# A change to a kernel

A Trainium2 kernel in raw Bass. Each change is traced through the code before it is run; then its result is given, and at the end why.

## The inputs

From the reference program:

~~~python
D_MODEL = 1024
BATCH = 1
SEQ = 256
DEPTH = 2
SSD_HEADS = 16
SSD_HEAD_DIM = 64
SSD_WIDTH = SSD_HEADS * SSD_HEAD_DIM
SSD_GROUPS = 4
SSD_STATE = 128
CONV_K = 4
SSD_CHUNK = 128
CONV_DIM = SSD_WIDTH + 2 * SSD_GROUPS * SSD_STATE
ATT_HEADS = 16
ATT_HEAD_DIM = 64
ATT_WIDTH = ATT_HEADS * ATT_HEAD_DIM
ATT_BRANCHES = ((128, 1), (512, 4), (2048, 16))
BAND_BLOCK = 128
MIX_WIDTH = SSD_WIDTH + ATT_WIDTH
IN_PROJ = SSD_WIDTH + CONV_DIM + SSD_HEADS + 3 * ATT_WIDTH
D_FF = 2816
EPS = 1e-6
DEPTH_2 = 1
CONV_DIM_2 = 512
CONV_WIDTH = 31
GLA_HEADS = 4
GLA_DK = 128
GLA_DV = 256
GLA_LOWRANK = 16
GLA_TAU = 16.0
GLA_CHUNK = 64
QK_DIM = GLA_HEADS * GLA_DK
V_DIM = GLA_HEADS * GLA_DV
N_BRANCH = 2
N_GROUPS = 4
EXPERTS_PER_GROUP = 8
N_EXPERTS = N_GROUPS * EXPERTS_PER_GROUP
TOP_K = 2
D_EXPERT = 512
N_MOD = 6
IN_SIZES = (2 * CONV_DIM_2, QK_DIM, QK_DIM, V_DIM, V_DIM, GLA_LOWRANK, N_BRANCH * D_MODEL)
_drawn_inputs = setup_inputs
def setup_inputs(seed=0):
    out = dict(first_inputs(seed))
    for name, value in second_inputs(seed + 1).items():
        if name != "x":
            out[name + "_2"] = value
    return out
def setup_inputs(seed=0):
    import zlib
    import numpy as np
    out = dict(_drawn_inputs(seed))
    spreads = {}
    factors = {'ffn1_norm': 3.5,
     'd_skip': 5.963,
     'ssd_norm': 3.205,
     'q_norm': 8.0,
     'k_norm': 8.0,
     'ffn2_norm': 5.293,
     'b_ada_2': 4.612,
     'g_norm1_2': 6.376,
     'b_dw_2': 64.0,
     'g_conv_ln_2': 64.0,
     'b_conv_ln_2': 200.0,
     'b_conv_pw_2': 157.92,
     'w_a2_2': 3.524,
     'b_a2_2': 34.582,
     'g_gla_norm_2': 8.0,
     'g_norm2_2': 5.044,
     'b_router_g_2': 22.965,
     'b_router_e_2': 80.078}
    for name, (base, spread) in spreads.items():
        noise = np.random.default_rng([zlib.crc32(name.encode()), seed]).standard_normal(out[name].shape)
        drawn = base * np.exp(spread * noise) if base else spread * noise
        out[name] = __import__('jax').numpy.asarray(drawn.astype(out[name].dtype))
    for name, factor in factors.items():
        out[name] = (out[name] * factor).astype(out[name].dtype)
    return out
~~~

## The kernel

This version passes the check below. Parts that the changes do not touch are left out, as marked.

~~~python
import itertools
from contextlib import ExitStack
import concourse.bass as bass
from concourse import mybir
import numpy as np
F32 = mybir.dt.float32
F32R = mybir.dt.float32r
U32 = mybir.dt.uint32
ALU = mybir.AluOpType
ACT = mybir.ActivationFunctionType
AX_X = mybir.AxisListType.X
P = 128
SEQ = 256
NT = SEQ // P
D = 1024
KD = D // P
# ... lines 17 to 20 left out
HEADS = 16
HD = 64
GROUPS = 4
HPG = HEADS // GROUPS
CONV_K = 4
XBC = 2048
NX = XBC // P
BLK = 256
# ... lines 29 to 36 left out
C_FFN1, C_MIX, C_FFN2, C_CW, C_CB, C_SSD, C_QN, C_KN = 0, 8, 16, 24, 88, 104, 112, 113
N_COLA = 114
# ... lines 39 to 59 left out
K_ID, K_TRI, K_MASK, K_IOTA = 0, 128, 256, 640
# ... lines 61 to 102 left out
def two_blocks(nc, d, out):
    fills = []
    slots, rows_d = [], []
    for l in range(DEPTH):
        fills += [(("mod", 2), 1), (("mod", 3), 1)] * l + [(("norm", 3 * l), 4)]
        fills += [(("ffn", 2 * l), NF)] + [("params", 4)] * (not l)
        fills += [(("mod", 4 * l), 1)] * l + [(("norm", 3 * l + 1), 4)] + [(("mod", 4 * l), 1)] * (not l)
        fills += [(("xbc", l), 8), (("dt", l), 1), (("z", l, 0), 1), (("xt", l), 4), (("bt", l), 1),
                  (("z", l, 1), 1), (("z", l, 2), 1), (("acum", l), 1), (("z", l, 3), 1), (("cb", l), 2)]
# ... lines 112 to 118 stand in the diff
    U1 = 3 * DEPTH
    A1 = 4 * DEPTH
    fills += [(("mod", 6), 1), (("mod", 7), 1), (("norm", U1), 4), ("modt", 1), ("shift", 1), ("a1", 1), (("qk2", 0), 1), ("a2", 2)]
# ... lines 122 to 132 left out
    FILL, RING, ROWD = Order(fills), Order(slots), Order(rows_d)
    AF = attention_fills()
    ctx = ExitStack()
    with ctx:
# ... lines 137 to 142 left out
                nc.sbuf_tensor("arena", [P, ARENA], F32) as arena:
# ... lines 144 to 184 left out
        cola = sb("cola", [P, 2, N_COLA])
# ... lines 186 to 211 left out
        ss, std, rstd, half_rstd = stat[:, 0:2], stat[:, 2:4], stat[:, 4:6], stat[:, 6:8]
        eps = stat[:, 12:13]
        gate_s = part([2, SEQ])
        hid = part([2, SEQ])
        xsc = part([NT, D])
        yatt = xsc
        here = at[0]
        xraw = part([NX, SEQ + CONV_K - 1])
        after = at[0]
# ... lines 221 to 225 left out
        xc = part([NX, SEQ])
        keys2 = xc.rearrange("p (e k) s -> p e k s", e=2)
        after = at[0]
        at[0] = here
        xdec = part([D])
        prev = part([GROUPS, BLK])
# ... lines 232 to 235 left out
        qk = part([NT, 2 * D])
# ... lines 237 to 251 left out
        gs, gss, gsr = tiny(8), tiny(8), tiny(8)
# ... lines 253 to 340 left out
        ident = konst[:, K_ID:K_ID + P]
# ... lines 342 to 353 left out
        filled = sem("filled")
        drained = [sem(f"drained{b}") for b in range(4)]
        acc_free = sem("acc_free")
# ... lines 357 to 366 left out
        std_ready2 = sem("std_ready2")
# ... lines 368 to 377 left out
        sq_ready = sem("sq_ready")
# ... lines 379 to 382 left out
        qk_ready = sem("qk_ready")
# ... lines 384 to 452 left out
        def wait_filled(eng, m):
            eng.wait_ge(filled, fill_count(m))
# ... lines 455 to 457 left out
        def wait_drained(eng, m0, i=0, j=0):
            m = m0 + j
            eng.wait_ge(drained[m % 4], i + (m // 4 + 1))
        def bank_of(m):
            return misc[:, m % 4, :]
# ... lines 463 to 465 left out
        def block_part(n):
            return ring[:, n % SLOTS, :].rearrange("p (k f) -> p k f", k=KD)
# ... lines 468 to 474 stand in the diff
            return sum(1 for n0, uses in SPLIT for u in range(n0, n0 + uses) if u <= n and u % SLOTS == n % SLOTS)
        def wait_split(eng, sems, n0, i=0, j=0):
# ... lines 477 to 516 left out
        def wait_pair_filled(eng, i, k):
            eng.wait_ge(filled, i * FILLS + (FILLED0 + k))
# ... lines 519 to 642 left out
        def _(pe):
# ... lines 644 to 647 left out
            def claim_bank(m0, i=0, j=0):
                m = m0 + j
                if m >= 4 or not isinstance(i, int):
                    pe.wait_ge(drained[m % 4], i + m // 4)
                return bank_of(m)
# ... lines 653 to 655 left out
            def turn(m0, src, groups):
                for q in groups:
                    b = claim_bank(m0 + q)
                    for kk in range(2):
                        for t in range(NT):
                            k = 2 * q + kk
                            mm = pe.transpose(b[:, kk * SEQ + t * P:kk * SEQ + (t + 1) * P],
                                              src[:, t, k * P:(k + 1) * P], ident)
                    mm.then_inc(filled, 1)
# ... lines 665 to 675 left out
            def row_of_rstd(u):
                pe.wait_ge(rstd_ready, u + 1)
                for t in range(NT):
                    mm = pe.matmul(acc[:, 0, t * P:(t + 1) * P], rstd[:, t:t + 1].to_broadcast([P, P]), ident,
                                   start=True, stop=True, skip_group_check=True)
                mm.then_inc(row_done, 1)
# ... lines 682 to 686 left out
            def first_gate_up(m0, n0, u):
# ... lines 688 to 713 left out
                mm.then_inc(filled, 1)
            def gate_up(m0, n0, i, c):
# ... lines 716 to 724 left out
                mm.then_inc(filled, 1)
# ... lines 726 to 745 left out
            def ffn(f, a, u, pieces=()):
                m0, n0, d0 = FILL["ffn", f], RING["ffn", f], ROWD["ffn", f]
                first_gate_up(m0, n0, u)
                if a:
                    pe.wait_ge(acc_free, a)
# ... lines 751 to 786 left out
            def toks_out(m0, n0, i, j):
# ... lines 788 to 790 left out
                for t in range(NT):
                    for k in range(KD):
                        mm = pe.matmul(b[:, t * BLK:(t + 1) * BLK], xnT[:, k, t * P:(t + 1) * P], w[:, k, :],
                                       start=(k == 0), stop=(k == KD - 1))
                mm.then_inc(freed[(n0 + j) % SLOTS], 1)
            def toks_split(m, j):
# ... lines 797 to 799 left out
                bank = claim_bank(m)
                wh, wl = w2_high_home(b), low_part(n)
                for t in range(NT):
                    ts = slice(t * P, (t + 1) * P)
                    for k in range(KD):
# ... lines 805 to 811 stand in the diff
                for t in range(NT):
                    ts = slice(t * P, (t + 1) * P)
# ... lines 814 to 827 stand in the diff
                    b = claim_bank(FILL["xbc", l] + j)
                    wh, wl = high_w_part(j - 8), low_part(n0 + j)
                    if j == 7:
                        bd = claim_bank(FILL["dt", l])
                    for c in range(2):
                        cs = slice(c * P, (c + 1) * P)
                        for k in range(KD):
                            mm = three(b[:, c * SEQ:(c + 1) * SEQ], wh[:, k, cs], wl[:, k, cs], xh[:, k, :], xl[:, k, :],
                                       k == 0, k == KD - 1)
                            if j == 7:
# ... lines 838 to 843 stand in the diff
                for q in range(4):
                    t, half = divmod(q, 2)
                    b = claim_bank(FILL["xt", l] + q)
                    for c in range(4):
                        mm = pe.transpose(b[:, c * P:(c + 1) * P], xc[:, half * 4 + c, t * P:(t + 1) * P], ident)
                    mm.then_inc(filled, 1)
                pe.wait_ge(xc_ready, 4 * l + 3)
                b = claim_bank(FILL["bt", l])
                for g in range(GROUPS):
                    mm = pe.transpose(b[:, g * P:(g + 1) * P], xc[:, 8 + g, 0:P], ident)
                mm.then_inc(filled, 1)
# ... lines 855 to 860 left out
                pe.matmul(b[:, 32:48], ones[:, :], adt[:, 0:HEADS], start=True, stop=True).then_inc(filled, 1)
                project(l, FILL["z", l, 3], 3)
                pe.wait_ge(xc_ready, 4 * (l + 1))
                for c in range(NT):
# ... lines 865 to 868 left out
                    mm.then_inc(filled, 1)
# ... lines 870 to 878 left out
                for s in range(8):
# ... lines 880 to 887 left out
                    mm.then_inc(filled, 1)
# ... lines 889 to 893 left out
                project(l, FILL["v", l, 0], 12)
                y_diag(6)
                project(l, FILL["v", l, 1], 13)
                y_diag(7)
                wait_drained(pe, FILL["bt", l])
                for q in range(2):
                    b = claim_bank(FILL["state", l] + q)
                    for gg in range(2):
                        g = 2 * q + gg
# ... lines 903 to 918 stand in the diff
                n0 = RING["wout", l]
                def scores(h):
                    q, k = turned_q(h // 2), keys2[:, h % 2, h // 2, :]
                    b = claim_bank(m0 + AF["S", h])
                    pe.matmul(b[:, 0:P], q[:, 0:P], k[:, 0:P], start=True, stop=True)
                    pe.matmul(b[:, P:3 * P], q[:, P:SEQ], k, start=True, stop=True).then_inc(filled, 1)
                def turn_weights(h):
                    pe.wait_ge(p_exp, HEADS * l + h + 1)
                    b = claim_bank(m0 + AF["T", h])
                    for c in range(3):
                        mm = pe.transpose(b[:, c * P:(c + 1) * P], sp3[:, h % 3, c * P:(c + 1) * P], ident)
                    mm.then_inc(filled, 1)
# ... lines 931 to 942 left out
                def out_rows(k, halves=range(2)):
                    n = n0 + k // 2
                    wait_drained(pe, m0 + AF["Y", (k - KD) // 2] if k >= KD else FILL["yt", l] + k // 2)
# ... lines 946 to 951 left out
                    for c in halves:
                        cs = slice(c * 512, (c + 1) * 512)
                        for t in range(NT):
                            ts = slice(t * P, (t + 1) * P)
                            if k < PLAIN:
                                mm = pe.matmul(acc[:, t, cs], yT[:, k, ts], w[:, k % 2, cs], start=(k == 0), stop=False,
                                               skip_group_check=True)
                            else:
# ... lines 960 to 972 stand in the diff
                        scores(h)
                    if 2 <= h < HEADS + 2:
# ... lines 975 to 979 left out
                    if h == 0:
                        pe.wait_ge(acc_free, a)
# ... lines 982 to 993 left out
            def modulation(p):
# ... lines 995 to 998 left out
                mm.then_inc(filled, 1)
            def w_in2():
# ... lines 1001 to 1004 left out
                mm.then_inc(filled, 1)
                for j in range(4):
                    cols_split(FILL["qk2", j], j)
                    if j == 0:
                        wait_drained(pe, FILL["a1"])
                        for q in range(2):
# ... lines 1011 to 1015 left out
                            mm.then_inc(filled, 1)
# ... lines 1017 to 1035 left out
            def pairs(k):
# ... lines 1037 to 1041 left out
                for t in range(NT):
# ... lines 1043 to 1051 left out
                    mm.then_inc(filled, 1)
            def cross():
# ... lines 1054 to 1059 left out
                mm.then_inc(filled, 1)
            def attended():
# ... lines 1062 to 1067 left out
                for h in range(GH):
# ... lines 1069 to 1076 left out
                    mm.then_inc(filled, 1)
            def squares():
                for h in range(GH):
                    wait_drained(pe, FILL["o"] + h)
                for q in range(2):
# ... lines 1082 to 1086 left out
                    mm.then_inc(filled, 1)
            def moment(k, name, src):
# ... lines 1089 to 1092 left out
                mm.then_inc(filled, 1)
            def conv_branch():
                pe.wait_ge(zs_ready, 1)
                for j in range(2):
# ... lines 1097 to 1099 left out
                    for q in range(2):
# ... lines 1101 to 1106 left out
                        mm.then_inc(freed[n % SLOTS] if q else filled, 1)
# ... lines 1108 to 1374 left out
        def _(pool):
# ... lines 1376 to 1417 left out
            for p in range(PIECES):
                ada = adas[p % 2]
                for k in range(KD):
# ... lines 1421 to 1423 left out
                    if k == 0:
                        if p >= 2:
                            pool.wait_ge(filled, fill_count(FILL["mod", p - 2]))
# ... lines 1427 to 1449 left out
            pool.wait_ge(acc_free, A1 + 1)
# ... lines 1451 to 1453 left out
        def _(act):
            n = [0]
            def step(ins):
                n[0] += 1
                ins.then_inc(act_step, 1)
                return n[0]
# ... lines 1460 to 1462 left out
            act.dma_start(ident, d["consts"][:, K_ID:K_ID + P]).then_inc(ident_in, 16)
# ... lines 1464 to 1467 left out
            def norm(u, gain, dst=xnT, shift=None):
                root_table(u)
                act.wait_ge(x_ready, 2 * u)
                act.activation(xsc[:, 1, :], x[:, 1, :], ACT.Square, accum_out=ss[:, 1:2]).then_inc(act_step, 1)
# ... lines 1472 to 1474 left out
                act.activation(std, ss, ACT.Sqrt, scale=1.0 / D, bias=eps).then_inc(std_ready, 1)
                act.wait_ge(rstd_ready, u + 1)
                act.activation(xsc[:, 1, :], x[:, 1, :], ACT.Copy, scale=rstd[:, 1:2]).then_inc(xsc_ready, 1)
                if gain:
                    turned(FILL["norm", u], (0, 2), dst, 0, gain, shift)
            def rows_high(u, gain):
                for q in range(4):
                    wait_filled(act, FILL["norm", u] + q)
                    b = bank_of(FILL["norm", u] + q)
                    for kk in range(2):
                        k = 2 * q + kk
                        ins = act.mul(xh[:, k, :], b[:, kk * SEQ:(kk + 1) * SEQ], gain(k))
# ... lines 1487 to 1495 stand in the diff
                act.activation(stat[:, 18 + 4 * u:20 + 4 * u], konst[:, K_ID:K_ID + 2], after_it)
                if not u:
                    act.activation(cact[:, :], first[:, 1, :], ACT.Silu).then_inc(cact_ready, 1)
                act.wait_ge(row_done, u + 1)
                act.activation(row_rstd[:, :], acc[:, 0, 0:SEQ], ACT.Copy).then_inc(row_ready, 1)
            def high_block(n0, i, j):
                s = (n0 + j) % SLOTS
                act.wait_ge(loaded[s], i * LOAD + LOAD * ((n0 + j) // SLOTS + 1))
                act.activation(high_b[:, s, :], ring[:, s, :], ACT.Copy).then_inc(high_in[s], 1)
            def high_rows(d0, i, c):
                s = (d0 + c) % SLOTS
                act.wait_ge(loaded_d[s], i * LOAD + LOAD * ((d0 + c) // SLOTS + 1))
                act.activation(high_r[:, s, :], ring_d[:, s, :], ACT.Copy).then_inc(high_in_d[s], 1)
# ... lines 1509 to 1520 left out
            def gate(m0, i, j):
                act.wait_ge(filled, i * 4 + fill_count(m0 + j))
                act.activation(gate_s[:, (m0 + j) % 2, :], bank_of(m0 + j)[:, 0:SEQ], ACT.Silu).then_inc(gate_ready, 1)
            def ffn(f, u):
# ... lines 1525 to 1542 left out
                rms(u, ACT.Silu)
# ... lines 1544 to 1549 left out
                            high_block(n0, 0, 2 + g)
                with act.Fori(0, (NF - 2) // 4 - 1) as i:
                    four(i, 2, False)
# ... lines 1553 to 1568 stand in the diff
                    n = n0 + 8 + b
                    if b >= HIGH_W - X_SPLIT:
                        wait_slot_read(act, n - HIGH_W)
                    act.wait_ge(loaded[n % SLOTS], LOAD * (n // SLOTS + 1))
                    act.activation(high_w(b), ring[:, n % SLOTS, :], ACT.Copy).then_inc(high_in[n % SLOTS], 1)
                def conv_silu(q):
                    act.wait_ge(conv_done, NX * l + 4 * (q + 1))
                    act.activation(xc[:, 4 * q:4 * q + 4, :], xc[:, 4 * q:4 * q + 4, :], ACT.Silu).then_inc(xc_ready, 1)
                def block_out(m, b, dst, func=ACT.Copy):
                    wait_slot_read(act, n0 + 8 + b)
                    for t in range(NT):
                        ins = act.activation(dst[:, t, :], bank_of(m)[:, t * BLK:(t + 1) * BLK], func,
                                             scale=rstd[:, t:t + 1])
                    ins.then_inc(drained[m % 4], 1)
                def first_taps(q):
                    for j in range(2 * q, 2 * q + 2):
                        wait_drained(act, FILL["xbc", l] + j)
                    for ch in range(4 * q, 4 * q + 4):
                        at_ = C_CW + (CONV_K - 1) * NX + ch
                        ins = act.activation(xc[:, ch, :], xraw[:, ch, CONV_K - 1:], ACT.Identity,
                                             scale=cola[:, l, at_:at_ + 1], bias=cola[:, l, C_CB + ch:C_CB + ch + 1])
# ... lines 1590 to 1630 left out
                act.activation(dl, de, ACT.Ln, bias=1.0).then_inc(dl_ready, 1)
# ... lines 1632 to 1636 left out
                act.activation(ex, nac, ACT.Exp, scale=-1.0).then_inc(decay_ready, 1)
                for s in range(8):
                    high_w_block(s + 7)
                    block_out(FILL["qk", l, s], 4 + s, qk[:, :, s * BLK:(s + 1) * BLK])
                    act.wait_ge(seg_ready, 8 * l + s + 1)
                    for r in range(HPG):
                        col = s // GROUPS * HEADS + s % GROUPS * HPG + r
                        ins = act.activation(seg[:, s % 2, r * P:(r + 1) * P], seg[:, s % 2, r * P:(r + 1) * P], ACT.Exp,
                                             bias=nac[:, col:col + 1], scale=-1.0)
                    ins.then_inc(seg_exp, 1)
                for j in range(4):
# ... lines 1648 to 1665 stand in the diff
                        act.activation(rqs, rq, ACT.Sqrt).then_inc(std_ready2, 1)
                    if j == 1:
                        for q in range(2):
                            m = FILL["state", l] + q
# ... lines 1670 to 1684 stand in the diff
                        ins = act.mul(keys2[hs, e, 2 * q:2 * q + 2, :],
                                      bank_of(m)[hs, :].rearrange("p (a b) -> p a b", a=2), cola[hs, l, C_KN:C_KN + 1])
                    ins.then_inc(drained[m % 4], 1)
            def out_high_piece(l, k):
                r = k // 2
                n = RING["wout", l] + r
                if k % 2 == 0:
                    act.wait_ge(loaded[n % SLOTS], LOAD * (n // SLOTS + 1))
                    if r == 4:
                        act.wait_ge(sq_ready, 2 * l + 2)
                    else:
                        wait_slot_read(act, RING["win", l] + 8 + {2: 13, 3: 15}[r] if r < 4 else RING["wout", l] + r - 3)
                act.activation(out_high(k), rows_part(n)[:, k % 2, :], ACT.Copy).then_inc(out_high_in, 1)
            def attention(l):
                m0 = FILL["att", l]
                scale = HD ** -0.5
                def values_turned(q):
                    m = m0 + AF["Y", q]
                    wait_filled(act, m)
                    act.activation(xl[:, 2 * q:2 * q + 2, :], bank_of(m).rearrange("p (a b) -> p a b", a=2),
                                   ACT.Copy).then_inc(y_high, 1)
                for h in range(HEADS + 2):
                    if h < HEADS:
                        act.wait_ge(smax_ready, HEADS * l + h + 1)
                        act.activation(sp3[:, h % 3, 0:P], sp3[:, h % 3, 0:P], ACT.Exp,
                                       bias=nmx[:, 2 * h:2 * h + 1], scale=scale, accum_out=den[:, 2 * h:2 * h + 1])
                        act.activation(sp3[:, h % 3, P:3 * P], sp3[:, h % 3, P:3 * P], ACT.Exp,
                                       bias=nmx[:, 2 * h + 1:2 * h + 2], scale=scale,
                                       accum_out=den[:, 2 * h + 1:2 * h + 2]).then_inc(p_exp, 1)
                    if h >= 2:
# ... lines 1715 to 1719 left out
                        act.activation(pT[:, hh % 2, :], bank_of(m)[:, 0:3 * P], ACT.Copy).then_inc(pt_ready, 1)
# ... lines 1721 to 1729 left out
            def decay_exp(s):
                act.wait_ge(lev_ready, s + 1)
                act.activation(lev_e[:, s % 2, :], lev_e[:, s % 2, :], ACT.Exp, scale=1.0 / TAU).then_inc(lev_exp, 1)
            def w_in2():
                m, n0 = FILL["a1"], RING["win2"]
                wait_filled(act, m)
                act.activation(a1T[0:RANK, :], bank_of(m)[0:RANK, 0:SEQ], ACT.Copy).then_inc(drained[m % 4], 1)
# ... lines 1737 to 1753 left out
                act.activation(u2h, xnT[:, :, :], ACT.Copy).then_inc(u2_high, 1)
# ... lines 1755 to 1761 left out
                act.activation(lev_e[:, 0, :], lev_e[:, 0, :], ACT.Ln, bias=1.0).then_inc(gl_log, 1)
# ... lines 1763 to 1784 left out
                for h in range(GH):
# ... lines 1786 to 1788 left out
                    act.activation(oT[:, 2 * h:2 * h + 2, :], bank_of(m).rearrange("p (a b) -> p a b", a=2),
                                   ACT.Copy).then_inc(drained[m % 4], 1)
# ... lines 1791 to 1796 left out
                act.activation(rgs, rg, ACT.Sqrt).then_inc(std2, 1)
                for j in range(8):
# ... lines 1799 to 1801 left out
                    if j == 4:
                        act.wait_ge(var2, 2)
                        act.activation(mean, mean, ACT.Sqrt).then_inc(std2, 1)
                    if j == 6:
                        act.wait_ge(zn_ready, 1)
                        for c in range(NC2):
                            ins = act.activation(zc[:, c, :], zc[:, c, :], ACT.Silu,
                                                 scale=colb[:, B_LG + c:B_LG + c + 1],
                                                 bias=colb[:, B_LB + c:B_LB + c + 1])
# ... lines 1811 to 1813 left out
                act.activation(u2h, oT, ACT.Copy).then_inc(u2_high, 1)
                for b in range(21, 29):
                    high(b)
            def gathered_experts():
                def high(i, half, x):
# ... lines 1819 to 1821 left out
                    act.activation(high_b[:, s, :], ring[:, s, :], ACT.Copy).then_inc(high_in[s], 1)
# ... lines 1823 to 1975 left out
            for t in range(NT):
# ... lines 1977 to 1979 left out
                act.activation(std[:, t:t + 1], ss[:, t:t + 1], ACT.Sqrt, scale=1.0 / D, bias=eps).then_inc(std_ready, 1)
# ... lines 1981 to 1985 left out
        def _(dve):
            n = [0]
            def step(ins):
                n[0] += 1
                ins.then_inc(dve_step, 1)
                return n[0]
            def after_step(s):
                dve.wait_ge(dve_step, s)
            def link(ins):
                after_step(step(ins))
# ... lines 1996 to 2007 left out
            def rms(u):
                dve.wait_ge(std_ready, u + 1)
                link(dve.reciprocal(rstd, std))
                dve.nop().then_inc(rstd_ready, 1)
            def inverse_rms(u):
                dve.tensor_scalar(ss, ss, 1.0 / D, EPS, ALU.mult, ALU.add).then_inc(var_ready, 1)
                rms(u)
            def norm(u, gain, shift=None):
                dve.tensor_tensor_reduce(xsc[:, 0, :], x[:, 0, :], x[:, 0, :], 1.0, 0.0, ALU.mult, ALU.add,
                                         ss[:, 0:1]).then_inc(var_ready, 1)
# ... lines 2018 to 2020 left out
                dve.tensor_scalar(xsc[:, 0, :], x[:, 0, :], rstd[:, 0:1], None, ALU.mult).then_inc(xsc_ready, 1)
                if gain:
                    turned(FILL["norm", u], (1, 3), xnT, 0, gain, shift)
            def rows_low(u, gain):
# ... lines 2025 to 2029 left out
                for q in range(4):
                    dve.wait_ge(xh_ready, 4 * (u - u // 3) + q + 1 if u % 3 == 0 else 4 * (u - u // 3 - 1) + q + 1)
                    b = bank_of(m0 + q)
                    for kk in range(2):
                        k = 2 * q + kk
                        ins = dve.scalar_tensor_tensor(out=xl[:, k, :], in0=b[:, kk * SEQ:(kk + 1) * SEQ],
# ... lines 2036 to 2061 left out
            def ffn(f, u, pieces=()):
# ... lines 2063 to 2066 left out
                def chunk(i, j, more_):
# ... lines 2068 to 2070 left out
                    dve.wait_ge(filled, i * 4 + fill_count(m0 + j))
# ... lines 2072 to 2092 left out
            def add_x(u, factor, wait_last, between=()):
                for c in range(2):
# ... lines 2095 to 2101 left out
                    for t in range(NT):
                        s = step(dve.scalar_tensor_tensor(out=x[:, t, cs], in0=acc[:, t, cs], scalar=factor(t),
                                                          in1=x[:, t, cs], op0=ALU.mult, op1=ALU.add))
                    after_step(s)
                    dve.nop().then_inc(x_ready, 1)
                dve.nop().then_inc(acc_free, 1)
            def heads_of(ap, n):
# ... lines 2109 to 2127 stand in the diff
                    dve.tensor_tensor(xraw[:, 2 * j:2 * j + 2, CONV_K - 1:],
                                      bank_of(m).rearrange("p (a b) -> p a b", a=2),
                                      row_rstd[:, :].unsqueeze(1).to_broadcast([P, 2, SEQ]), ALU.mult)\
                        .then_inc(drained[m % 4], 1)
                def convolve(q):
# ... lines 2133 to 2136 left out
                    for k in range(CONV_K - 1):
                        for ch in range(4 * q, 4 * q + 4):
                            if k:
                                after_step(last[ch])
                            ins = dve.scalar_tensor_tensor(out=xc[:, ch, :], in0=xraw[:, ch, k:k + SEQ],
                                                           scalar=taps(ch)(k), in1=xc[:, ch, :],
                                                           op0=ALU.mult, op1=ALU.add)
                            if k < CONV_K - 2:
                                last[ch] = step(ins)
                            else:
# ... lines 2147 to 2153 stand in the diff
                raw(2)
                low_w_block(-3)
                raw(3)
                low_w_block(-2)
                convolve(1)
                raw(4)
                low_w_block(-1)
                raw(5)
                low_w_block(0)
# ... lines 2163 to 2168 left out
                for t in range(NT):
                    ins = dve.scalar_tensor_tensor(out=dr[:, t * HEADS:(t + 1) * HEADS],
# ... lines 2171 to 2182 left out
                for t in range(NT):
                    hs = slice(t * HEADS, (t + 1) * HEADS)
                    ins = dve.scalar_tensor_tensor(out=adt[:, hs], in0=dtv[:, hs], scalar=-1.0,
# ... lines 2186 to 2236 left out
                def squares(part_, t):
                    if t == 0:
                        for j in range(4):
                            wait_drained(dve, FILL["qk", l, 4 * part_ + j])
# ... lines 2241 to 2254 left out
                dve.tensor_scalar(rq, rq, 1.0 / HD, EPS, ALU.mult, ALU.add).then_inc(sq_ready, 1)
                low_w_block(15)
                dve.wait_ge(std_ready2, 2 * l + 1)
                link(dve.reciprocal(rqr, rqs))
                for t in range(NT):
                    ins = dve.tensor_tensor(heads_of(qk[:, t, :], 32), heads_of(qk[:, t, :], 32),
                                            rqr[:, t * 32:(t + 1) * 32].unsqueeze(2).to_broadcast([P, 32, HD]),
                                            ALU.mult)
                ins.then_inc(qk_ready, 1)
# ... lines 2264 to 2269 left out
                dve.nop().then_inc(acc_free, 1)
                for q in range(2):
# ... lines 2272 to 2274 left out
                    dve.tensor_tensor(heads_of(o, 8), heads_of(bank_of(m), 8),
                                      ex[:, HEADS + 8 * q:HEADS + 8 * q + 8].unsqueeze(2).to_broadcast([P, 8, HD]),
# ... lines 2277 to 2279 left out
                    link(dve.tensor_tensor(xtok[:, 1, cs], xtok[:, 1, cs], o, ALU.add))
                dve.tensor_tensor(xtok[:, 0, :], xtok[:, 0, :], z[:, 0, :], ALU.mult).then_inc(gated, 1)
                link(dve.tensor_tensor(xtok[:, 1, :], xtok[:, 1, :], z[:, 1, :], ALU.mult))
                for g in range(GROUPS):
                    of = xtok[:, 1, g * BLK:(g + 1) * BLK]
# ... lines 2285 to 2296 stand in the diff
                        ins = dve.tensor_scalar(keys2[hs, e, 2 * q:2 * q + 2, :],
                                                bank_of(m)[hs, :].rearrange("p (a b) -> p a b", a=2),
                                                cola[hs, l, C_KN:C_KN + 1], None, ALU.mult)
# ... lines 2300 to 2305 left out
            def attention(l):
                m0 = FILL["att", l]
# ... lines 2308 to 2420 left out
            def branches():
# ... lines 2422 to 2523 left out
                for k in range(KD):
                    ins = dve.scalar_tensor_tensor(out=oT[:, k, :], in0=oT[:, k, :],
# ... lines 2526 to 2533 left out
            def merge():
                for j in range(8):
                    wait_drained(dve, FILL["gates", j])
                for q in range(4):
# ... lines 2538 to 2542 left out
                    for c in range(2):
                        k = 2 * q + c
                        ins = dve.scalar_tensor_tensor(out=merged[:, k, :], in0=bank_of(m)[:, c * SEQ:(c + 1) * SEQ],
# ... lines 2546 to 2661 left out
            def gathered_experts():
# ... lines 2663 to 2749 left out
                for t in range(NT):
                    dve.wait_ge(scattered, t + 1)
                    for c in range(2):
                        cs = slice(c * 512, (c + 1) * 512)
                        ins = dve.tensor_tensor(y2[:, t, cs], acc[:, t, cs], rowf[:, 0, cs], ALU.mult)
                    ins.then_inc(y_ready, 1)
                    last_sum(t)
            def experts():
# ... lines 2758 to 2766 left out
                def add_expert(i, half):
                    dve.wait_ge(acc_free, i * 2 + (A1 + 1 + half))
                    wait_pair_summed(dve, half, i, CPE - 1)
                    for t in range(NT):
                        for c in range(2):
# ... lines 2772 to 2774 left out
                            ins = dve.scalar_tensor_tensor(out=y2[:, t, cs], in0=acc[:, t, cs], scalar=w,
# ... lines 2776 to 2814 left out
            for l in range(DEPTH):
# ... lines 2816 to 2830 left out
                for q in range(2, 4):
                    dve.wait_ge(y_high, 6 * l + q - 1)
                    m = FILL["yt", l] + q
                    for k in range(2 * q, 2 * q + 2):
                        ins = dve.scalar_tensor_tensor(out=y_low_of(k), in0=bank_of(m)[:, k % 2 * SEQ:(k % 2 + 1) * SEQ],
# ... lines 2836 to 2896 left out
~~~

## The check

Each version is built for the chip and then run in the instruction-level simulator with its race detector on. The run must end, and the outputs must be finite and agree with the reference within bounds. A version can fail by a data race, a semaphore race, a deadlock, NaN or inf, wrong values, a read of memory that it has not written, or a refusal by the build. The simulator fills memory that was never written with NaN and refuses most reads of bytes that still belong to an earlier tile.

## Change 1, to the kernel above

~~~diff
--- before.py
+++ after.py
@@ -112,7 +112,7 @@
         for j in range(8):
             fills += [(("qk", l, j), 1), (("bc", l, j), 1)]
         fills += [(("v", l, 0), 1), (("v", l, 1), 1), (("state", l), 2), (("v", l, 2), 1), (("off", l), 2),
-                  (("v", l, 3), 1), (("qkt", l), 8), (("yt", l), 4), (("att", l), 2 * HEADS + 4),
+                  (("qkt", l), 4), (("v", l, 3), 1), (("kt", l), 4), (("yt", l), 4), (("att", l), 2 * HEADS + 4),
                   (("mod", 4 * l + 1), 1), (("norm", 3 * l + 2), 4), (("ffn", 2 * l + 1), NF)]
         slots += [(("ffn", 2 * l), NF), (("win", l), 24), (("wout", l), 8), (("ffn", 2 * l + 1), NF)]
         rows_d += [(("ffn", 2 * l), NF), (("ffn", 2 * l + 1), NF)]
@@ -468,7 +468,7 @@
         KH = KD // 2
         def expert_part(a, x):
             return a[:, (RING["moe"] + x) % SLOTS, :].rearrange("p (k f) -> p k f", k=KH)
-        X_SPLIT = 6
+        X_SPLIT = 7
         SPLIT = [(RING[k], uses) for k, uses in slots if k[0] == "ffn" or k == "moe"]
         SPLIT += [(RING["win", l] + 8 - X_SPLIT, 16 + X_SPLIT) for l in range(DEPTH)]
         def split_count(n):
@@ -805,7 +805,7 @@
                         mm = three(bank[:, t * BLK:(t + 1) * BLK], u2h[:, k, ts], u2l[:, k, ts], wh[:, k, :], wl[:, k, :],
                                    k == 0, k == KD - 1)
                 mm.then_inc(freed[n % SLOTS], 1)
-            def project(l, m, b):
+            def project(l, m, b, between=None):
                 n = RING["win", l] + 8 + b
                 wait_split(pe, low_in, n)
                 to = claim_bank(m)
@@ -814,14 +814,13 @@
                     for k in range(KD):
                         mm = three(to[:, t * BLK:(t + 1) * BLK], xh[:, k, ts], xl[:, k, ts],
                                    high_w_part(b)[:, k, :], low_part(n)[:, k, :], k == 0, k == KD - 1)
+                    if t == 0 and between:
+                        between()
                 mm.then_inc(freed[n % SLOTS], 1)
             def ssd_and_projections(l, a):
                 n0 = RING["win", l]
                 for j in range(8 - X_SPLIT):
                     cols_out(FILL["xbc", l] + j, n0 + j, 0, 0, u=None if j else 3 * l + 1)
-                    if j == 0:
-                        pe.wait_ge(acc_free, a)
-                        row_of_rstd(3 * l + 1)
                 pe.wait_ge(xs_low, l + 1)
                 for j in range(8 - X_SPLIT, 8):
                     wait_split(pe, low_in, n0 + j)
@@ -838,6 +837,9 @@
                                 md = pe.matmul(bd[:, c * HEADS:(c + 1) * HEADS], xnT[:, k, cs], wdt[:, l, k, :],
                                                start=(k == 0), stop=(k == KD - 1))
                     mm.then_inc(freed[(n0 + j) % SLOTS], 1)
+                    if j == 1:
+                        pe.wait_ge(acc_free, a)
+                        row_of_rstd(3 * l + 1)
                 md.then_inc(filled, 1)
                 project(l, FILL["z", l, 0], 0)
                 pe.wait_ge(xc_ready, 4 * l + 2)
@@ -903,16 +905,19 @@
                         mm = pe.matmul(b[:, gg * BLK:(gg + 1) * BLK], btok[:, g, :], xdec[:, g * BLK:(g + 1) * BLK],
                                        start=True, stop=True)
                     mm.then_inc(filled, 1)
-                project(l, FILL["v", l, 2], 14)
-                for q in range(2):
-                    wait_drained(pe, FILL["state", l] + q)
-                for q in range(2):
-                    b = claim_bank(FILL["off", l] + q)
-                    for gg in range(2):
-                        g = 2 * q + gg
-                        mm = pe.matmul(b[:, gg * BLK:(gg + 1) * BLK], xc[:, 12 + g, P:SEQ], prev[:, g, :],
-                                       start=True, stop=True)
-                    mm.then_inc(filled, 1)
+                def earlier_rows():
+                    for q in range(2):
+                        wait_drained(pe, FILL["state", l] + q)
+                    for q in range(2):
+                        b = claim_bank(FILL["off", l] + q)
+                        for gg in range(2):
+                            g = 2 * q + gg
+                            mm = pe.matmul(b[:, gg * BLK:(gg + 1) * BLK], xc[:, 12 + g, P:SEQ], prev[:, g, :],
+                                           start=True, stop=True)
+                        mm.then_inc(filled, 1)
+                project(l, FILL["v", l, 2], 14, earlier_rows)
+                pe.wait_ge(qk_ready, l + 1)
+                turn(FILL["qkt", l], qk[:, :, 0:D], range(4))
                 project(l, FILL["v", l, 3], 15)
             def attention_and_out(l, a):
                 m0 = FILL["att", l]
@@ -960,13 +965,12 @@
                                 mm = three(acc[:, t, cs], y_high_of(k)[:, ts], y_low_of(k)[:, ts], out_high(k)[:, cs],
                                            wl[:, cs], False, k == 15, skip_group_check=True)
                     return mm
-                pe.wait_ge(qk_ready, l + 1)
-                turn(FILL["qkt", l], qk[:, :, 0:D], range(4))
-                turn(FILL["qkt", l] + 4, qk[:, :, D:2 * D], range(4))
+                turn(FILL["kt", l], qk[:, :, D:2 * D], range(4))
                 pe.wait_ge(ysd_ready, l + 1)
                 turn(FILL["yt", l], xtok, range(4))
-                for q in range(8):
+                for q in range(4):
                     wait_drained(pe, FILL["qkt", l] + q)
+                    wait_drained(pe, FILL["kt", l] + q)
                 rows_left = iter([(k, c) for k in range(14) for c in range(2)])
                 for h in range(HEADS + 3):
                     if h < HEADS:
@@ -1487,9 +1491,9 @@
                     ins.then_inc(xh_ready, 1)
             def root_table(u):
                 act.activation(stat[:, 16 + 4 * u:18 + 4 * u], konst[:, K_ID:K_ID + 2], ACT.Sqrt)
-            def root_of_squares(u, tiles=range(NT)):
-                for t in tiles:
-                    s = step(act.activation(xsc[:, t, :], x[:, t, :], ACT.Square, accum_out=ss[:, t:t + 1]))
+            def root_of_squares(u, scratch=xsc):
+                for t in range(NT):
+                    s = step(act.activation(scratch[:, t, :], x[:, t, :], ACT.Square, accum_out=ss[:, t:t + 1]))
                 act.wait_ge(act_step, s)
                 act.activation(std, ss, ACT.Sqrt, scale=1.0 / D, bias=eps).then_inc(std_ready, 1)
             def rms(u, after_it):
@@ -1553,16 +1557,17 @@
                 four(0, NF - 4, True)
             def ssd_and_projections(l):
                 n0 = RING["win", l]
-                root_of_squares(3 * l + 1)
                 for q in range(4):
                     wait_drained(act, FILL["norm", 3 * l + 1] + q)
                 act.activation(xh[:, :, :], xnT[:, :, :], ACT.Copy).then_inc(xs_high, 1)
                 wait_summed(act, ROWD["ffn", 2 * l], 0, NF - 2)
                 wait_summed(act, ROWD["ffn", 2 * l], 0, NF - 1)
-                for b in (-6, -5):
+                for b in (-7, -6, -5):
                     n = n0 + 8 + b
                     act.wait_ge(loaded[n % SLOTS], LOAD * (n // SLOTS + 1))
                     act.activation(high_w(b), ring[:, n % SLOTS, :], ACT.Copy).then_inc(high_in[n % SLOTS], 1)
+                    if b == -7:
+                        root_of_squares(3 * l + 1, z)
                 rms(3 * l + 1, ACT.Silu)
                 act.wait_ge(rstd_ready, 3 * l + 2)
                 def high_w_block(b):
@@ -1648,18 +1653,24 @@
                     if j == 0:
                         high_w_block(15)
                     if j == 3:
-                        wait_filled(act, FILL["off", l] + 1)
-                        flat_keys = keys2.rearrange("p e k s -> p (e k s)")
-                        act.activation(flat_keys[HD:P, 0:KD * SEQ], ident[HD:P, 0:1].to_broadcast([HD, KD * SEQ]),
-                                       ACT.Copy)
-                        act.activation(flat_keys[0:HD, KD * SEQ:], ident[0:HD, HD:HD + 1].to_broadcast([HD, KD * SEQ]),
-                                       ACT.Copy)
+                        for q in range(4):
+                            m = FILL["qkt", l] + q
+                            wait_filled(act, m)
+                            act.mul(qk[:, :, q * SEQ:(q + 1) * SEQ], bank_of(m).rearrange("p (a b) -> p a b", a=2),
+                                    cola[:, l, C_QN:C_QN + 1]).then_inc(drained[m % 4], 1)
                         act.wait_ge(gated, l + 1)
                         for g in range(GROUPS):
                             ins = act.activation(xdt[:, 0, g * BLK:(g + 1) * BLK], xtok[:, 0, g * BLK:(g + 1) * BLK],
                                                  ACT.Square, accum_out=gs[:, g:g + 1])
                         s = step(ins)
                         act.wait_ge(act_step, s)
+                        act.wait_ge(sq_ready, 2 * l + 2)
+                        act.activation(gss, gs, ACT.Sqrt, scale=1.0 / BLK, bias=eps).then_inc(std_ready2, 1)
+                    if j == 2:
+                        wait_filled(act, FILL["off", l] + 1)
+                        flat_keys = keys2.rearrange("p e k s -> p (e k s)")
+                        act.activation(flat_keys[HD:P, 0:KD * SEQ], ident[HD:P, 0:1].to_broadcast([HD, KD * SEQ]),
+                                       ACT.Copy)
                     block_out(FILL["v", l, j], 12 + j, v[:, :, j * BLK:(j + 1) * BLK])
                     if j == 0:
                         act.wait_ge(sq_ready, 2 * l + 1)
@@ -1670,15 +1681,8 @@
                             wait_filled(act, m)
                             act.activation(prev[:, 2 * q:2 * q + 2, :], bank_of(m).rearrange("p (a b) -> p a b", a=2),
                                            ACT.Copy).then_inc(drained[m % 4], 1)
-                act.wait_ge(sq_ready, 2 * l + 2)
-                act.activation(gss, gs, ACT.Sqrt, scale=1.0 / BLK, bias=eps).then_inc(std_ready2, 1)
-                for q in range(4):
-                    m = FILL["qkt", l] + q
-                    wait_filled(act, m)
-                    act.mul(qk[:, :, q * SEQ:(q + 1) * SEQ], bank_of(m).rearrange("p (a b) -> p a b", a=2),
-                            cola[:, l, C_QN:C_QN + 1]).then_inc(drained[m % 4], 1)
                 for q in range(2):
-                    m = FILL["qkt", l] + 4 + q
+                    m = FILL["kt", l] + q
                     wait_filled(act, m)
                     for e in range(2):
                         hs = slice(e * HD, (e + 1) * HD)
@@ -2109,19 +2113,21 @@
                 return ap.rearrange("p (h e) -> p h e", h=n)
             def ssd_and_projections(l):
                 n0 = RING["win", l]
-                rms(3 * l + 1)
                 def low_w_block(b):
                     n = n0 + 8 + b
                     wait_split(dve, high_in, n)
                     dve.tensor_tensor(ring_low[:, n % SLOTS, :], ring[:, n % SLOTS, :],
                                       high_w(b).bitcast(F32), ALU.subtract).then_inc(low_in[n % SLOTS], 1)
-                link(dve.memset(xraw[:, :, 0:CONV_K - 1], 0.0))
                 def taps(ch):
                     return lambda k: cola[:, l, C_CW + k * NX + ch:C_CW + k * NX + ch + 1]
                 dve.wait_ge(xs_high, l + 1)
                 dve.tensor_tensor(xl[:, :, :], xnT[:, :, :], xh[:, :, :].bitcast(F32), ALU.subtract)\
                     .then_inc(xs_low, 1)
+                low_w_block(-7)
+                rms(3 * l + 1)
+                link(dve.memset(xraw[:, :, 0:CONV_K - 1], 0.0))
                 low_w_block(-6)
+                low_w_block(-5)
                 def raw(j):
                     m = FILL["xbc", l] + j
                     wait_slot_read(dve, n0 + j)
@@ -2147,7 +2153,6 @@
                                 ins.then_inc(conv_done, 1)
                 dve.wait_ge(row_ready, 3 * l + 2)
                 raw(0)
-                low_w_block(-5)
                 raw(1)
                 low_w_block(-4)
                 convolve(0)
@@ -2285,12 +2290,13 @@
                     ins = dve.tensor_tensor_reduce(xdt[:, 1, g * BLK:(g + 1) * BLK], of, of, 1.0, 0.0, ALU.mult, ALU.add,
                                                    gs[:, GROUPS + g:GROUPS + g + 1])
                 ins.then_inc(sq_ready, 1)
+                link(dve.memset(keys2[0:HD, 1, :, :], 0.0))
                 dve.wait_ge(std_ready2, 2 * l + 2)
                 link(dve.reciprocal(gsr, gss))
                 dve.tensor_tensor(heads_of(flat, 8), heads_of(flat, 8), gsr.unsqueeze(2).to_broadcast([P, 8, BLK]),
                                   ALU.mult).then_inc(ysd_ready, 1)
                 for q in range(2, 4):
-                    m = FILL["qkt", l] + 4 + q
+                    m = FILL["kt", l] + q
                     wait_filled(dve, m)
                     for e in range(2):
                         hs = slice(e * HD, (e + 1) * HD)
~~~

### Trace

**Step 1. The diff, in order.**
- `fills`: `("qkt", l)` shrinks from 8 to 4 and precedes `("v", l, 3)`. A new `("kt", l)` of 4 follows it. The total is unchanged.
- `X_SPLIT` 6 to 7: block `n0 + 1` becomes a high/low block.
- PE `project` gets `between`, called after token tile 0. `row_of_rstd` moves behind xbc block 1.
- PE: `off` runs inside v2, `qkt` runs between v2 and v3, and attention turns only `kt`.
- ACT: `root_of_squares` takes a scratch (`z`) and runs after high block -7. The `qkt` drain and the `gss` root move into j==3. One half of the key zeros moves to j==2, and the other half leaves ACT.
- DVE: `rms` and the `xraw` memset follow `low_w_block(-7)`. `low_w_block(-5)` is earlier. A new memset covers `keys2[0:HD, 1]`, and `kt` is renamed.

**Step 2. Banks around v2.** Let v2 be fill m. Then v0, v1, state0, state1 are m-4..m-1, off is m+1, m+2, qkt is m+3..m+6, v3 is m+7, kt is m+8..m+11. PE claims in this order: m, m+1, m+2, m+3..m+6, m+7, m+8... This is the list order. Is a bank taken while live? `claim_bank` waits for the drain of m-4 each time: off0 waits v1, off1 waits state0, qkt0 waits state1, qkt1 waits v2, qkt2 and qkt3 wait off0 and off1, v3 waits qkt0, kt0..kt2 wait qkt1..qkt3, and kt3 waits v3. v2 stays open in bank m%4 while off writes the next two banks. The zero region of a first matmul is one bank, so v2's tile 1 is unharmed.

**Step 3. Can these waits close a circle?** PE inside v2 needs state0 and state1 drained. ACT does that at j==1, after v1's `block_out` and before anything of v2. At j==2 ACT waits `FILL["off", l] + 1`, which PE raises in `between`, without needing v2 drained. Then `block_out` waits for v2's freed increment, which comes after tile 1. No circle there.

**Step 4. PE's `qk_ready` wait.** DVE raises it after `std_ready2` 2l+1, which ACT raises at j==0, and after `low_w_block(15)`, whose high half is `high_w_block(15)` at j==0. Neither needs qkt. PE's qkt1 needs v2 drained by ACT at j==2, and qkt2/qkt3 need DVE's off drains, which follow `qk_ready`. All are reachable.

**Step 5. ACT j==3.** It waits qkt0..3 filled, drains them, then waits `gated` (DVE, after off), then `sq_ready` 2l+2. DVE raises that before its own `std_ready2` 2l+2 wait, with only the memset between. Then `block_out` v3 waits PE. PE's v3 needs qkt0 drained, which ACT has already done at the top of j==3, and low block 15, made earlier. The old place of the `gss` root was after v3; the new one no longer needs v3. The circle stays open.

**Step 6. `filled` counts.** v fills increment `freed`, not `filled`, so off and qkt raise `filled` in the order off0, off1, qkt0..3, kt0..3, yt. The list has the same relative order. The body of `fill_count` is left out; whether it treats the name `kt` like `qkt` is not shown.

**Step 7. Overwriting `qk`.** `turn` group q reads columns q*256 to q*256+255 of both tiles. ACT writes `qk[:, :, q*SEQ:(q+1)*SEQ]`, the same columns, after fill q. Group q+1 reads others, and kt reads D and up. No overlap is left unordered.

**Step 8. Key zeros.** `keys2` lies over `xc`, 16 chunks, with e=1 being chunks 8..15. Could the DVE memset of partitions 0..63 hit chunks 12..15 while PE reads them for off? DVE drains both off fills (its multiply reads `bank_of(m)`, followed by `gated`) before the memset. The exact wait line is left out, but ACT also gates the other half on off+1. B chunks 8..11 were read by earlier PE work. The ACT half at j==2 covers partitions 64..127 of e=0, chunks 0..7, last used by the xt turns.

**Step 9. Key zeros against key values.** ACT's kt writes for e=1 use `hs` = 64..127 and for e=0 use 0..63. The memset covers e=1 on 0..63, which is disjoint. PE sees it because `link` waits for its completion before `ysd_ready`, and PE waits `ysd_ready` before `scores`. ACT's half precedes its kt drains, waited for by `wait_drained(pe, FILL["kt", l] + q)`. All 16 x 256 columns of the off-half partitions are zeroed: 8*256 by each engine.

**Step 10. Split counts.** `SPLIT` now starts at `n0 + 1` with 23 uses. ACT makes high blocks -7, -6, -5, then the later ones. DVE makes low -7, -6, -5, then -4 onward, with the old `-5` line removed. PE's split loop starts at j=1, `high_w_part(-7)`. One high and one low increment per block agree. `high_w_block` waits for a reader when b - `HIGH_W` >= -7, which now includes the new first occupant. The slot formula of `high_w` is not printed; three initial blocks fit if `HIGH_W` is at least three. The call `high_w_block(s + 7)` before `block_out` of 4+s points to at least four, else it would wait on an unread block.

**Step 11. The start of the layer.** PE: block 0 by `cols_out`, wait `xs_low`, block 1 (needs low -7), then `acc_free` and `row_of_rstd`. Is `rstd_ready` reachable? ACT: high -7, `root_of_squares`, `std_ready`, high -6 and -5, then `rms` waits `row_done`. DVE: xl, low -7, `rms`, memset, low -6, low -5, then `row_ready`. High -6 and -5 wait only for loads. Those depend on slots used by the FFN, which PE frees first. PE's `row_done` needs only DVE's `rms`. Four xbc fills fit before `raw(0)` must drain. No deadlock appears.

**Step 12. `z` as scratch.** ACT writes squares over `z` at a time when `z` was idle. Its placement is in left-out lines. The write comes after `wait_summed` on NF-2 and NF-1, so FFN operands of PE are finished. If `z` overlapped `xraw`, the DVE memset follows `std_ready`. `z`'s later writer is ACT's `block_out`, behind `act.wait_ge(act_step, s)` in `root_of_squares`. It must already be disjoint from `xh`, `xl` and the high blocks, since those are live when z is produced.

**Step 13. Moved reads of `ss`, `std`, `x`.** The root now runs after the norm drains, so it is later than any writer of `x`. DVE's xl write loses its `std_ready` wait, yet `xs_high` still orders it after the norm fills' drains, which PE made after the FFN. The `acc` bank for the rstd row is guarded by `acc_free`, and ACT's `row_done` wait covers its read. Values are unchanged, except that block 1 uses the three-product form, which stays close to fp32.

**Step 14. Legality.** `memset` on VectorE over SBUF with partitions starting at 0 is ordinary. The `qkt` drain is an ACT read of PSUM into SBUF, as before. A left-out caller passing tiles to `root_of_squares` is not visible.

**Step 15. Weighing.** Nothing printed fails. The riskiest new access is the scratch write into `z`, closed as far as printed by the two `wait_summed` lines and `std_ready`. Next is the `keys2` memset, closed by `ysd_ready` on the reader side. What remains is the unseen placement of `z`, of `high_w` and of `fill_count`. The forecast is a pass.

Verdict before the run: it passes the check (chance of passing: 77 in 100).

### Result

The version passed the check.

## Why change 1 passed

A near version failed with a data race:

~~~text
RaceCondition: Single-core race (core 0)
WRITE(arena) without proper synchronization with prior op WRITE(arena) which is Activation instruction #214, but this WRITE is only synchronized with Activation instructions through #207.
Prior Instruction I-9820 : ACT Activation wait:S[filled]>=53 out=[dt.float32@arena_set+8240:[[32512, 128], [1, 512]]] in=[dt.float32@misc_set+1024:[[2048, 128], [1, 512]], 0, 1, 0] func=ActivationFunctionType.Copy  update:S[drained2]++1
Current Instruction I-9823 : ACT Activation out=[dt.float32@arena_set+2087984:[[32512, 64], [1, 2048]]] in=[dt.float32@konst_set+45056:[[704, 64], [0, 2048]], 0, 1, 0] func=ActivationFunctionType.Copy 
~~~

From that version to this one (the hunks that bear on the fault; 10 others are left out):

~~~diff
--- before.py
+++ after.py
@@ -1667,9 +1668,7 @@
                         act.activation(gss, gs, ACT.Sqrt, scale=1.0 / BLK, bias=eps).then_inc(std_ready2, 1)
                     if j == 2:
+                        wait_filled(act, FILL["off", l] + 1)
                         flat_keys = keys2.rearrange("p e k s -> p (e k s)")
                         act.activation(flat_keys[HD:P, 0:KD * SEQ], ident[HD:P, 0:1].to_broadcast([HD, KD * SEQ]),
-                                       ACT.Copy)
-                        wait_filled(act, FILL["off", l] + 1)
-                        act.activation(flat_keys[0:HD, KD * SEQ:], ident[0:HD, HD:HD + 1].to_broadcast([HD, KD * SEQ]),
                                        ACT.Copy)
                     block_out(FILL["v", l, j], 12 + j, v[:, :, j * BLK:(j + 1) * BLK])
@@ -2291,4 +2291,5 @@
                                                    gs[:, GROUPS + g:GROUPS + g + 1])
                 ins.then_inc(sq_ready, 1)
+                link(dve.memset(keys2[0:HD, 1, :, :], 0.0))
                 dve.wait_ge(std_ready2, 2 * l + 2)
                 link(dve.reciprocal(gsr, gss))
~~~

The place where it could most easily have broken is the ACT fill of `flat_keys[HD:P, 0:KD * SEQ]` at `j == 2`. The near version's message gives its target: element 2087984 = 64 × 32512 + 7216, so partitions 64 to 127, columns 7216 to 9263 of `arena`. The prior write is a 512-column copy from bank 2 at column 8240, inside that range. It matches the copy into `prev`. If it is `q` 0, `xdec` (1024) and `prev` (1024) exactly fill the first key half.

In the near version this fill stood before `wait_filled(act, FILL["off", l] + 1)`, so nothing showed the earlier ACT write complete: synchronized through #207, prior write #214. This version puts the wait first. PE raises that count only after `wait_drained(pe, FILL["state", l] + q)` and after the `off` products that read `prev[:, g, :]`. The wait therefore orders both the writes and PE's reads before the zeros. The message names only the write pair; the PE read hazard follows from the code, not run.

The deciding rule is the message's: a later Activation write to the same bytes as an earlier Activation write needs a completion wait or an explicit drain.

The other half is now DVE's `memset(keys2[0:HD, 1, :, :], 0.0)`, issued after DVE uses the `off` banks; its exact wait is left out.

On a chip. No chip run of this version is shown, and a pass in the simulator leaves that open.

The trace in hindsight. The forecast was right, but the real risk was closed only in passing. Step 3 has the needed order: ACT waits `FILL["off", l] + 1` and PE first needs the state drains. Step 8 is false in "chunks 0..7, last used by the xt turns": by the message's addresses, a copy into `prev` lands at columns 1024 to 1535 of that half, and `off` reads `prev` later. Step 15 thus ranked `z` as riskiest. Step 10's "else it would wait on an unread block" does not prove four: with `HIGH_W` three, the wait would be for block 4+s, which `block_out` waits for anyway. Steps 6, 10, 11 and 12 rested on left-out lines or guesses; the pass settles for the simulator the `kt` count, the high slots and the placement of `z`.

To carry over. When a fill of a reused buffer is moved relative to a wait, list every name laid over its bytes, and check that the wait still precedes the fill and covers both the last writer, even on the same engine, and the last reader.
